# A change to a kernel

A Trainium2 kernel in Tile for eight cores. Each change is traced through the code before it is run; then its result is given, and at the end why.

## The inputs

From the reference program:

~~~python
D_MODEL = 1024
BATCH = 1
SEQ = 256
DEPTH = 1
HEAD_DIM = 128
H_DELTA = D_MODEL // HEAD_DIM
DK_DELTA = HEAD_DIM
DV_DELTA = HEAD_DIM
CONV_WIDTH = 4
CHUNK = 64
H_DIFF = D_MODEL // HEAD_DIM
DH_DIFF = HEAD_DIM // 2
DV_DIFF = HEAD_DIM
Q_BLOCK = 128
N_BUCKETS = 32
MAX_DISTANCE = 128
N_EXPERTS = 32
TOP_K = 4
D_FF = D_MODEL
SWIGLU_LIMIT = 7.0
SWIGLU_ALPHA = 1.702
EXPERT_BLOCK = 256
EPS = 1e-6
W_DELTA_QK = H_DELTA * DK_DELTA
W_DELTA_V = H_DELTA * DV_DELTA
W_DIFF_QK = H_DIFF * 2 * DH_DIFF
W_DIFF_V = H_DIFF * DV_DIFF
CONV_CH = 2 * W_DELTA_QK + W_DELTA_V
IN_SPLITS = (W_DELTA_QK, W_DELTA_QK, W_DELTA_V, W_DELTA_V, H_DELTA, H_DELTA,
             W_DIFF_QK, W_DIFF_QK, W_DIFF_V, D_MODEL, D_MODEL)
D_IN = sum(IN_SPLITS)
kernel_name = 'hybrid_gdn_diffattn_moe_block'
_drawn_inputs = setup_float32
def setup_float32(seed: int = 0) -> dict:
    key = jax.random.key(0)
    ks = jax.random.split(key, 24)
    def nrm(k, shape, scale):
        return scale * jax.random.normal(k, shape, jnp.float32)
    dt = jnp.exp(jax.random.uniform(ks[5], (DEPTH, H_DELTA), jnp.float32, math.log(1e-3), math.log(1e-1)))
    return {
        'x': nrm(ks[0], (BATCH, SEQ, D_MODEL), 1.0),
        'g_mix': 1.0 + nrm(ks[1], (DEPTH, D_MODEL), 0.02),
        'w_in': nrm(ks[2], (DEPTH, D_MODEL, D_IN), D_MODEL ** -0.5),
        'b_gate': nrm(ks[3], (DEPTH, 2, D_MODEL), 0.1),
        'conv_w': nrm(ks[4], (DEPTH, CONV_WIDTH, CONV_CH), CONV_WIDTH ** -0.5),
        'a_log': jnp.log(jax.random.uniform(ks[6], (DEPTH, H_DELTA), jnp.float32, 1.0, 16.0)),
        'dt_bias': dt + jnp.log(-jnp.expm1(-dt)),
        'g_delta_out': 1.0 + nrm(ks[7], (DEPTH, DV_DELTA), 0.02),
        'q_norm': 1.0 + nrm(ks[8], (DEPTH, DH_DIFF), 0.02),
        'k_norm': 1.0 + nrm(ks[9], (DEPTH, DH_DIFF), 0.02),
        'lambda_q1': nrm(ks[10], (DEPTH, DH_DIFF), 0.1),
        'lambda_k1': nrm(ks[11], (DEPTH, DH_DIFF), 0.1),
        'lambda_q2': nrm(ks[12], (DEPTH, DH_DIFF), 0.1),
        'lambda_k2': nrm(ks[13], (DEPTH, DH_DIFF), 0.1),
        'g_subln': 1.0 + nrm(ks[14], (DEPTH, DV_DIFF), 0.02),
        'rel_bias': nrm(ks[15], (N_BUCKETS, H_DIFF), 0.5),
        'w_o': nrm(ks[16], (DEPTH, D_MODEL, D_MODEL), D_MODEL ** -0.5),
        'g_ffn': 1.0 + nrm(ks[17], (DEPTH, D_MODEL), 0.02),
        'w_router': nrm(ks[18], (DEPTH, D_MODEL, N_EXPERTS), D_MODEL ** -0.5),
        'b_router': nrm(ks[19], (DEPTH, N_EXPERTS), 0.01),
        'w_up': nrm(ks[20], (DEPTH, N_EXPERTS, D_MODEL, 2 * D_FF), D_MODEL ** -0.5),
        'b_up': nrm(ks[21], (DEPTH, N_EXPERTS, 2 * D_FF), 0.02),
        'w_down': nrm(ks[22], (DEPTH, N_EXPERTS, D_FF, D_MODEL), D_FF ** -0.5),
        'b_down': nrm(ks[23], (DEPTH, N_EXPERTS, D_MODEL), 0.02),
    }
def setup_float32(seed=0):
    import zlib
    import numpy as np
    out = dict(_drawn_inputs(seed))
    spreads = {}
    factors = {'lambda_q1': 5.385, 'b_up': 5.65, 'b_down': 6.483, 'g_delta_out': 3.145}
    for name, (base, spread) in spreads.items():
        noise = np.random.default_rng([zlib.crc32(name.encode()), seed]).standard_normal(out[name].shape)
        drawn = base * np.exp(spread * noise) if base else spread * noise
        out[name] = __import__('jax').numpy.asarray(drawn.astype(out[name].dtype))
    for name, factor in factors.items():
        out[name] = (out[name] * factor).astype(out[name].dtype)
    return out
def setup_inputs():
    return {k: jnp.asarray(v).astype(jnp.bfloat16) for k, v in setup_float32(0).items()}
~~~

## The kernel

This version passes the check below. Parts that the changes do not touch are left out, as marked.

~~~python
from contextlib import ExitStack
import numpy as np
import ml_dtypes
import concourse.bass as bass
from concourse import mybir
BF = mybir.dt.bfloat16
HF = mybir.dt.float16
F32 = mybir.dt.float32
A = mybir.AluOpType
ACT = mybir.ActivationFunctionType
AX = mybir.AxisListType
ET = mybir.EngineType
EPS = 1e-6
ALL = [list(range(8))]
CAP = 64
# ... lines 16 to 33 left out
def _consts():
# ... lines 35 to 55 left out
    s4 = np.zeros((4, 2, 4, CAP), np.float32)
    for k in range(4):
        s4[k, 0, k, :] = 1
        s4[k, 1, k, :] = 2
    bf = ml_dtypes.bfloat16
    return _pack(keep), _pack(mixc), oh.astype(bf), s4.reshape(4, 8 * CAP).astype(bf), np.eye(128).astype(np.float16)
def kernel(tc, ins, outs):
    nc = tc.nc
    V, S, T, G, SP = nc.vector, nc.scalar, nc.tensor, nc.gpsimd, nc.sync
# ... lines 65 to 69 left out
    h_s4 = nc.inline_tensor(cs4, name="cst_s4")
    h_id = nc.inline_tensor(cid, name="cst_id")
    pid = nc.partition_id()
    def dep(a, b):
        tc.add_manual_dep(
            a.ins, b.ins.name,
# ... lines 76 to 86 stand in the diff
        ident = sb([128, 128], HF, "ident")
        identb = sb([128, 128], BF, "identb")
        xo = sb([32, 1024], BF, "xo")
        bup = sb([4, 2048], BF, "bup")
# ... lines 91 to 101 stand in the diff
        wrg = sb([128, 8, 32], F32, "wrg")
        br = sb([32, 32], BF, "br")
        mst = ExitStack()
        cur[0] = mst.enter_context(tc.sbuf_pool(name="mx", bufs=1))
        def ckc(n):
            a, b = koff[n]
            return CK[:, a:b]
        CM = sb([128, cm.shape[1]], HF, "CM")
# ... lines 110 to 125 stand in the diff
        for t in range(2):
            SP.dma_start(out=x_sb[:, t, :], in_=ins["x"][0, t * 128:(t + 1) * 128, :])
        S.dma_start(out=ident[:], in_=h_id[:])
        S.dma_start(out=rows[0:8, :], in_=ins["g_mix"].rearrange("o (k c) -> (o k) c", k=8))
# ... lines 130 to 144 stand in the diff
        SP.dma_start(out=wba[:], in_=w3[:, :, 4096:4112])
        for i in range(3, 9):
            load_wi(i)
        adt = sb([128, 2], BF, "adt")
        G.dma_start(out=adt[:, 0:1], in_=ins["a_log"][:, :].partition_broadcast(128)[:, 0, :])
        G.dma_start(out=adt[:, 1:2], in_=ins["dt_bias"][:, :].partition_broadcast(128)[:, 0, :])
        lmb = sb([128, 4, 64], BF, "lmb")
        rb = sb([32, 1], BF, "rb")
        G.dma_start(out=rb[:], in_=ins["rel_bias"][:, :])
        oh = sb([32, 384], BF, "oh")
        G.dma_start(out=oh[:], in_=h_oh[:])
        for i, n in enumerate(["lambda_q1", "lambda_q2", "lambda_k1", "lambda_k2"]):
            G.dma_start(out=lmb[:, i, :], in_=ins[n][:, :].partition_broadcast(128)[:, 0, :])
        wo = sb([128, 1024], BF, "wo")
        d = SP.dma_start(out=wo[:], in_=ins["w_o"][0])
        dep(d, chain[-3])
        chain.append(d)
        for t in range(2):
            G.dma_start(out=xo[t * 16:(t + 1) * 16, :], in_=ins["x"][0, bass.ds(pid * 16 + t * 128, 16), :])
        wr = sb([128, 8, 32], BF, "wr")
        G.dma_start(out=wr[:], in_=ins["w_router"][0].rearrange("(k p) e -> p k e", p=128))
        G.dma_start(out=br[:], in_=ins["b_router"][:, :].partition_broadcast(32)[:, 0, :])
        G.dma_start(out=bup[:], in_=ins["b_up"][0])
        G.dma_start(out=bdn[:], in_=ins["b_down"][0])
        G.dma_start(out=s4[:].rearrange("k a c -> k (a c)"), in_=h_s4[:])
        wu = [[[None] * 2 for _ in range(4)] for _ in range(4)]
        wd = [[None] * 4 for _ in range(4)]
        def bulk(e):
            src = ins["w_up"][0, e].rearrange("(h k p) c -> h p k c", p=128, k=4)
            for pr in range(2):
                for kh in range(2):
                    for b in range(2):
                        c = pr * 2 + b
                        w = wp.tile([128, 4, 512], BF, name=f"wu{e}_{c}_{kh}", tag="w")
                        d = SP.dma_start(out=w[:], in_=src[kh][:, :, c * 512:(c + 1) * 512])
                        dep(d, chain[-3])
                        chain.append(d)
                        wu[e][c][kh] = w
            for c in range(4):
                w = wp.tile([128, 2, 1024], BF, name=f"wd{e}_{c}", tag="w")
                d = SP.dma_start(out=w[:], in_=ins["w_down"][0, e, c * 256:(c + 1) * 256, :].rearrange("(k p) c -> p k c", p=128))
                dep(d, chain[-3])
                chain.append(d)
                wd[e][c] = w
        bulk(0)
        bulk(1)
        trif = sb([128, 256], F32, "trif")
        epsT = sb([128, 1], F32, "epsT")
        one1 = sb([1, 128], HF, "one1")
        xpad = sb([128, 3, 260], HF, "xpad")
# ... lines 195 to 206 stand in the diff
            S.activation(e, e, ACT.Exp, scale=-1.0)
            S.activation(e, e, ACT.Ln, bias=1.0)
            S.activation(e, e, ACT.Exp, scale=-1.0)
        def rsq(dst, src, scale):
            S.activation(dst, src, ACT.Ln, bias=epsT[:, 0:1], scale=scale)
# ... lines 212 to 295 stand in the diff
            ATm = sb([128, 7, 2, 128], HF, "ATm")
            for n in range(2):
                V.tensor_tensor(ATm[:, n], AT[:, 0:3:2, :], cc(f"m{n}").unsqueeze(1).to_broadcast([128, 2, 128]), A.mult)
            for n in range(3, 7):
                G.tensor_tensor(ATm[:, n], AT[:, 0:3:2, :], cc(f"m{n}").unsqueeze(1).to_broadcast([128, 2, 128]), A.mult)
            TTc, Tc = [None, None], [None, None]
            def ev(c, dst, src):
                if c == 0:
                    V.tensor_copy(dst, src)
                else:
                    S.copy(dst, src)
            for c in range(2):
                pP = bank([128, 128], F32, f"pP0{c}")
                T.matmul(pP[:], lhsT=ident[:], rhs=ident[:], start=True, stop=False)
                T.matmul(pP[:], lhsT=ATm[:, 0, c, :], rhs=ident[:], start=False, stop=True)
                TTc[c] = sb([128, 128], HF, f"TT0{c}", tag=f"TT{c}", bufs=2)
# ... lines 312 to 322 stand in the diff
                    pP = bank([128, 128], F32, f"pP{n}{c}")
                    T.matmul(pP[:], lhsT=ident[:], rhs=ident[:], start=True, stop=False)
# ... lines 325 to 341 stand in the diff
                    if n < 6:
                        T.matmul(p2[:, 0, :], lhsT=TTc[c][:], rhs=IP[c][:], start=True, stop=True)
                        Tc[c] = sb([128, 128], HF, f"T{n}{c}", tag=f"T{c}", bufs=2)
                    T.matmul(p2[:, 1, :], lhsT=IP[c][:], rhs=TTc[c][:], start=True, stop=True)
                    TTc[c] = sb([128, 128], HF, f"TT{n}{c}", tag=f"TT{c}", bufs=2)
                    if n < 6:
# ... lines 348 to 353 stand in the diff
            T.matmul(pw1[:, 0, :], lhsT=TTc[0][:], rhs=v2[:, 0, :], start=True, stop=True)
            T.matmul(pw1[:, 1, :], lhsT=nA[:], rhs=TTc[1][:], start=True, stop=True)
            S.copy(BT[:], pw1[:, 1, :])
            V.tensor_copy(ww[:, 0, :], pw1[:, 0, :])
            pw2 = bank([128, 128], F32, "pw2")
            T.matmul(pw2[:], lhsT=TTc[1][:], rhs=v2[:, 1, :], start=True, stop=False)
            yield
# ... lines 361 to 363 left out
            T.matmul(po[:], lhsT=ww[:, 0, :], rhs=QKT[:, 0:2, :], start=True, stop=False)
            yield
            T.matmul(po[:, 128:256], lhsT=ww[:, 1, :], rhs=QKT[:, 2, :], start=False, stop=True)
            so = sb([128, 256], BF, "so")
            S.activation(so[:], po[:], ACT.Square)
            og1 = sb([128, 256], F32, "og1")
            V.tensor_tensor(og1[:], po[:], G1[:], A.mult)
            yield
            pno = bank([128, 256], F32, "pno")
            T.matmul(pno[:], lhsT=ckc("ones"), rhs=so[:], start=True, stop=True)
            rno = sb([128, 256], F32, "rno")
            rsq(rno[:], pno[:], 1.0 / 128)
            yield
# ... lines 377 to 383 stand in the diff
                    T.matmul(px[:], lhsT=mixT[:, t * 128:(t + 1) * 128], rhs=wo[:, h * 512:(h + 1) * 512], start=True, stop=True)
                    if h == 0:
                        V.tensor_copy(part[:, t, h * 512:(h + 1) * 512], px[:])
                    else:
                        S.copy(part[:, t, h * 512:(h + 1) * 512], px[:])
            sh["part"] = part
        def decay():
            V.tensor_copy(trif[:, 0:128], cc("tri"))
            pba = bank([128, 2, 16], F32, "pba")
            for t in range(2):
                for k in range(8):
                    T.matmul(pba[:, t, :], lhsT=hT[:, k, t * 128:(t + 1) * 128], rhs=wba[:, k, :], start=(k == 0), stop=(k == 7))
            ba = sb([128, 2, 2], F32, "ba")
            for t in range(2):
                V.tensor_scalar(ba[:, t, :].unsqueeze(2), pba[:, t].rearrange("p (b h) -> p b h", b=2)[:, :, bass.ds(pid, 1)], rs[:, t:t + 1], None, A.mult)
# ... lines 399 to 405 left out
            V.tensor_scalar(av[:], ba[:, :, 1], adf[:, 1:2], None, A.add)
            V.tensor_scalar(beta[:], ba[:, :, 0], -40.0, None, A.max)
            S.activation(ab[:], av[:], ACT.Abs)
            S.activation(ab[:], ab[:], ACT.Exp, scale=-1.0)
            S.activation(ea[:], adf[:, 0:1], ACT.Exp)
            S.activation(ab[:], ab[:], ACT.Ln, bias=1.0)
            V.scalar_tensor_tensor(gg[:], av[:], 0.0, ab[:], A.max, A.add)
            V.tensor_scalar(gg[:], gg[:], ea[:, 0:1], -1.0, A.mult, A.mult)
            gb2 = sb([128, 2, 128], F32, "gb2")
            for t in range(2):
                V.tensor_copy(gb2[:, t, :], gg[:, t:t + 1].to_broadcast([128, 128]))
            yield
            sig(beta[:])
# ... lines 419 to 426 left out
            E = sb([128, 3, 128], F32, "E")
            sh["E"] = E
            V.tensor_scalar(E[:, 0:2, :].rearrange("p a b -> p (a b)"), pg[:, 0:256], gcc[:, 0:1], 0.0, A.subtract, A.min)
            V.tensor_scalar(E[:, 2, :], pg[:, 128:256], gcc[:, 1:2], 0.0, A.subtract, A.min)
            S.activation(E[:], E[:], ACT.Exp)
            yield
            V.scalar_tensor_tensor(E[:, 0, :], E[:, 0, :], beta[:, 0:1], cc("tri"), A.mult, A.mult)
            V.tensor_scalar(E[:, 1, :], E[:, 1, :], beta[:, 0:1], None, A.mult)
            V.scalar_tensor_tensor(E[:, 2, :], E[:, 2, :], beta[:, 1:2], cc("tri"), A.mult, A.mult)
            yield
        def side():
            pf = bank([1, 384], F32, "pf")
            T.matmul(pf[:], lhsT=rb[:], rhs=oh[:], start=True, stop=True)
            fb = sb([1, 384], HF, "fb")
            V.tensor_copy(fb[:], pf[:])
            V.memset(fb[:, 256:384], -60000.0)
            fd = nc.dram_tensor("fd_scratch", [1, 384], HF)
            fw = G.dma_start(out=fd[:, :], in_=fb[:])
# ... lines 445 to 457 stand in the diff
                yield
                proj(pd[:], slot, range(4, 8))
                V.tensor_tensor(qks[:, i, :], pd[:], rsb[:], A.mult)
                yield
            sqd = sb([128, 2, 256], BF, "sqd")
            S.activation(sqd[:], qks[:], ACT.Square)
# ... lines 464 to 470 stand in the diff
                V.scalar_tensor_tensor(qkd[:, i, :], qks[:, i, :], qkg[:, i:i + 1], rnd[:, i, :], A.mult, A.mult)
            yield
# ... lines 473 to 479 stand in the diff
            for t in range(2):
                S.activation(vd[:, t, :], pvd[:, t, :], ACT.Copy, scale=rs[:, t:t + 1])
            mx = sb([128, 2, 2], F32, "mx")
            zs = sb([128, 2, 2], F32, "zs")
            P1 = sb([128, 2, 384], F32, "P1", tag="s3")
            for m in range(2):
# ... lines 486 to 493 left out
                yield
                for t, sl in enumerate([slice(0, 128), slice(128, 384)]):
                    S.activation(P1[:, m, sl], pS[:, sl], ACT.Exp, bias=mx[:, m, t:t + 1], accum_out=zs[:, m, t:t + 1])
                yield
# ... lines 498 to 501 left out
            V.tensor_reduce(ld[:], lp[:], AX.X, A.add)
            S.activation(ld[:], ld[:], ACT.Exp)
            V.tensor_scalar(nlam[:], ld[:, 0:1], ld[:, 1:2], 0.2, A.subtract, A.add)
            V.reciprocal(zs[:], zs[:])
            V.tensor_scalar(zs[:, 1, :], zs[:, 1, :], nlam[:, 0:1], -1.0, A.mult, A.mult)
            yield
            at = sb([128, 384], HF, "at")
            for t, sl in enumerate([slice(0, 128), slice(128, 384)]):
                V.tensor_scalar(P1[:, 1, sl], P1[:, 1, sl], zs[:, 1, t:t + 1], None, A.mult)
                V.scalar_tensor_tensor(at[:, sl], P1[:, 0, sl], zs[:, 0, t:t + 1], P1[:, 1, sl], A.mult, A.add)
                yield
            pat = bank([128, 3, 128], HF, "pat")
# ... lines 514 to 522 left out
            S.activation(sod[:], pod[:], ACT.Square)
            yield
            pnod = bank([128, 256], F32, "pnod")
            T.matmul(pnod[:], lhsT=ckc("ones"), rhs=sod[:], start=True, stop=True)
            od = sb([128, 256], F32, "od")
            rod = sb([128, 256], F32, "rod")
            rsq(rod[:], pnod[:], 1.0 / 128)
            V.tensor_tensor(od[:], pod[:], rod[:], A.mult)
            sh["od"] = od
            yield
            za = sb([128, 256], F32, "za")
            sg = sb([128, 3, 256], F32, "sg", tag="s3")
            for q in range(3):
                pz = bank([128, 256], F32, f"pz{q}")
                proj(pz[:], 6 + q, range(0, 4))
                yield
                proj(pz[:], 6 + q, range(4, 8))
                if q == 0:
                    V.tensor_tensor(za[:], pz[:], rsb[:], A.mult)
                    V.tensor_scalar(sg[:, 0, :], za[:], -40.0, None, A.max)
                else:
                    V.tensor_tensor(sg[:, q, :], pz[:], rsb[:], A.mult)
                    V.tensor_scalar(sg[:, q, :], sg[:, q, :], rowT[:, 29 + q:30 + q], -40.0, A.add, A.max)
                yield
            sig(sg[:])
            yield
            V.scalar_tensor_tensor(za[:], za[:], rowT[:, 32:33], sg[:, 0, :], A.mult, A.mult)
            V.tensor_tensor(G1[:], za[:], sg[:, 1, :], A.mult)
# ... lines 551 to 573 stand in the diff
            c.wait_inc(c.sems[0], inc, acquire=[recv[:]])
        pxt = bank([128, 8, 2, 16], F32, "pxt")
        for k in range(8):
            T.matmul(pxt[:, k], lhsT=xo[:, k * 128:(k + 1) * 128], rhs=ident[0:32, 0:32], start=(k == 0), stop=False)
        for k in range(8):
            for t in range(2):
                T.matmul(pxt[:, k, t, :], lhsT=recv[:, t, k * 128:(k + 1) * 128], rhs=ckc("sel16"), start=False, stop=(k == 7 and t == 1))
# ... lines 581 to 587 stand in the diff
            T.matmul(pxr[h][:], lhsT=ident[0:32, 0:32], rhs=xo[:, sl], start=True, stop=False)
            for t in range(2):
                T.matmul(pxr[h][:], lhsT=ckc(f"selr{t}"), rhs=recv[:, t, sl], start=False, stop=(t == 1))
            S.activation(jr[:, sl], pxr[h][:], ACT.Square, accum_out=ssr[:, h:h + 1])
        rr = sb([32, 1], F32, "rr")
        V.tensor_scalar(rr[:], ssr[:, 0:1], ssr[:, 1:2], 1.0 / 1024, A.add, A.mult)
        S.activation(rr[:], rr[:], ACT.Ln, bias=epsT[0:32, 0:1])
        S.activation(rr[:], rr[:], ACT.Exp, scale=-0.5)
        plg = bank([32, 32], F32, "plg")
        for k in range(8):
            T.matmul(plg[:], lhsT=x2T[:, k, :], rhs=wrg[:, k, :], start=(k == 0), stop=(k == 7))
        lg = sb([32, 32], F32, "lg")
        V.scalar_tensor_tensor(lg[:], plg[:], rr[:, 0:1], br[:], A.mult, A.add)
# ... lines 601 to 608 left out
        S.activation(ex[:], lg[:], ACT.Exp, bias=nm[:, 0:1])
        S.activation(hrow[:, 512:1024], pxr[1][:], ACT.Copy, scale=rr[:, 0:1])
        V.tensor_tensor(lr[:], lr[:], lg[:], A.not_equal)
        esum = sb([32, 1], F32, "esum")
        V.scalar_tensor_tensor(ex[:], ex[:], 1.0, lr[:], A.mult, A.mult, accum_out=esum[:])
# ... lines 614 to 623 left out
        cur[0] = st.enter_context(tc.sbuf_pool(name="moe", bufs=1, reuse_waits="tile"))
        wl = sb([128, 2, 4], F32, "wl")
        for t in range(2):
            V.tensor_copy(wl[:, t, :], hgf[:, t, bass.ds(pid * 4 + 512, 4)])
        mk = sb([128, 2, 4], BF, "mk")
        V.tensor_scalar(mk[:], wl[:], 0.0, None, A.is_gt)
        ppos = bank([128, 2, 4], F32, "ppos")
        T.matmul(ppos[:, 0, :], lhsT=ckc("su"), rhs=mk[:, 0, :], start=True, stop=True)
        T.matmul(ppos[:, 1, :], lhsT=ckc("ones"), rhs=mk[:, 0, :], start=True, stop=False)
        T.matmul(ppos[:, 1, :], lhsT=ckc("su"), rhs=mk[:, 1, :], start=False, stop=True)
        posm = sb([128, 2, 4], F32, "posm")
        V.scalar_tensor_tensor(posm[:], ppos[:], 1.0, mk[:], A.add, A.mult)
        Pm = sb([128, 2, 4, CAP], BF, "Pm")
        Pw = sb([128, 2, 4, 2, CAP], BF, "Pw")
        for t in range(2):
            for e in range(4):
                V.tensor_scalar(Pm[:, t, e, :], ckc("iota"), posm[:, t, e:e + 1], None, A.is_equal)
        xsT = sb([128, 8, 4, CAP], BF, "xsT")
        for k in range(8):
# ... lines 643 to 710 stand in the diff
            c.wait_inc(c.sems[0], inc, acquire=[recv2[:]])
        orow = sb([32, 1024], BF, "orow")
        for h in range(2):
            sl = slice(h * 512, (h + 1) * 512)
            pr2 = bank([32, 512], F32, f"pr2{h}")
            for t in range(2):
                T.matmul(pr2[:], lhsT=ckc(f"selr{t}"), rhs=recv2[:, t, sl], start=(t == 0), stop=(t == 1))
            V.tensor_tensor(orow[:, sl], pr2[:], x2r[:, sl], A.add)
        with tc.collective(replica_groups=ALL, shared_outs=[og[:]], sems=1) as c:
            inc = c.remote_dma_broadcast_einops(og[:], orow[:], remote_sem=c.sems[0],
                                                repeat="R (t p) f -> S (R p) t f", sizes={"p": 16})
            c.wait_inc(c.sems[0], inc, acquire=[og[:]])
        for t in range(2):
            (SP if t == 0 else S).dma_start(out=out[0, t * 128:(t + 1) * 128, :], in_=og[:, t, :])
~~~

## The check

Each version is built for the chip and then run in the instruction-level simulator with its race detector on. The run must end, and the outputs must be finite and agree with the reference within bounds. A version can fail by a data race, a semaphore race, a deadlock, NaN or inf, wrong values, a read of memory that it has not written, or a refusal by the build. The simulator fills memory that was never written with NaN and refuses most reads of bytes that still belong to an earlier tile. Tile gives a tile its slot at its first write; tiles of one tag take their slots in the order in which the code first writes them, while other ready work may be reordered; a deadlock over slots is found when the kernel is built.

## Change 1, to the kernel above

~~~diff
--- before.py
+++ after.py
@@ -76,11 +76,13 @@
             mybir.DependencyInfo(mybir.DependencyClass.Sync, mybir.DependencyReason.DATA), reason="order")
     with ExitStack() as st:
         cp = st.enter_context(tc.sbuf_pool(name="cp", bufs=1))
-        wp = st.enter_context(tc.sbuf_pool(name="wp", bufs=22))
+        wp = st.enter_context(tc.sbuf_pool(name="wp", bufs=30))
         cur = [cp]
         ps = st.enter_context(tc.psum_pool(name="ps", bufs=1))
         def sb(shape, dt, name, tag=None, bufs=None):
             return cur[0].tile(shape, dt, name=name, tag=tag or name, bufs=bufs)
+        def big(shape, dt, name):
+            return wp.tile(shape, dt, name=name, tag="w")
         def bank(shape, dt, name, tag="b", bufs=8):
             return ps.tile(shape, dt, name=name, tag=tag, bufs=bufs)
         CK = sb([128, ck.shape[1]], HF, "CK")
@@ -91,11 +93,8 @@
         bdn = sb([4, 1024], BF, "bdn")
         s4 = sb([4, 8, CAP], BF, "s4")
         rowT = sb([128, 40], F32, "rowT")
-        recv = sb([128, 2, 1024], HF, "recv")
         hgf = sb([128, 2, 544], F32, "hgf")
         hg = hgf[:].rearrange("p t f -> p (t f)").bitcast(BF).rearrange("p (t f) -> p t f", t=2)
-        recv2 = sb([128, 2, 1024], BF, "recv2")
-        og = sb([128, 2, 1024], BF, "og")
         x2r = sb([32, 1024], F32, "x2r")
         hrowf = sb([32, 544], F32, "hrowf")
         hrow = hrowf[:].bitcast(BF)
@@ -110,16 +109,18 @@
         def cc(n):
             a, b = moff[n]
             return CM[:, a:b]
-        x_sb = sb([128, 2, 1024], BF, "x_sb", tag="x4")
-        rows = sb([34, 128], BF, "rows")
-        wi = sb([128, 9, 8, 128], BF, "wi")
-        offs = [0, 1024, 2048, 5136, 4112, 6160, 3072, 7184, 8208]
+        x_sb = big([128, 2, 1024], BF, "x_sb")
+        rows = sb([8, 128], BF, "rows")
+        rowsB = sb([26, 128], BF, "rowsB")
+        wib = [big([128, 2, 8, 128], BF, f"wi{i}") for i in range(5)]
+        wi = [wib[i // 2][:, i % 2] for i in range(9)]
+        offs = [1024, 0, 2048, 5136, 4112, 6160, 3072, 7184, 8208]
         w3 = ins["w_in"][0].rearrange("(k p) c -> p k c", p=128)
         wba = sb([128, 8, 16], BF, "wba")
         cw = ins["conv_w"][0]
         chain = []
         def load_wi(i):
-            d = SP.dma_start(out=wi[:, i], in_=w3[:, :, bass.ds(pid * 128 + offs[i], 128)])
+            d = SP.dma_start(out=wi[i], in_=w3[:, :, bass.ds(pid * 128 + offs[i], 128)])
             if len(chain) >= 3:
                 dep(d, chain[-3])
             chain.append(d)
@@ -130,15 +131,15 @@
         S.preload_act_table_set("natural_log_exp_and_others")
         load_wi(0)
         load_wi(1)
-        G.dma_start(out=rows[8:16, :], in_=ins["g_ffn"].rearrange("o (k c) -> (o k) c", k=8))
-        for g in range(3):
-            G.dma_start(out=rows[18 + 4 * g:22 + 4 * g, :], in_=cw[:, bass.ds(pid * 128 + g * 1024, 128)])
+        for g in (1, 0, 2):
+            G.dma_start(out=rowsB[4 * g:4 + 4 * g, :], in_=cw[:, bass.ds(pid * 128 + g * 1024, 128)])
+        G.dma_start(out=rowsB[12:20, :], in_=ins["g_ffn"].rearrange("o (k c) -> (o k) c", k=8))
         for i, n in enumerate(["q_norm", "k_norm"]):
             for m in range(2):
-                G.dma_start(out=rows[16 + i:17 + i, m * 64:(m + 1) * 64], in_=ins[n][:, :])
-        G.dma_start(out=rows[30:32, :], in_=ins["b_gate"][0, :, bass.ds(pid * 128, 128)])
-        G.dma_start(out=rows[32:33, :], in_=ins["g_delta_out"][:, :])
-        G.dma_start(out=rows[33:34, :], in_=ins["g_subln"][:, :])
+                G.dma_start(out=rowsB[20 + i:21 + i, m * 64:(m + 1) * 64], in_=ins[n][:, :])
+        G.dma_start(out=rowsB[22:24, :], in_=ins["b_gate"][0, :, bass.ds(pid * 128, 128)])
+        G.dma_start(out=rowsB[24:25, :], in_=ins["g_delta_out"][:, :])
+        G.dma_start(out=rowsB[25:26, :], in_=ins["g_subln"][:, :])
         G.dma_start(out=CM[:], in_=h_m[:])
         G.dma_start(out=CK[:], in_=h_k[:])
         load_wi(2)
@@ -195,12 +196,12 @@
         ident2 = sb([128, 2, 128], HF, "ident2")
         dg = sb([128, 12, 128], HF, "dg")
         qkg = sb([128, 2], F32, "qkg")
-        hT = sb([128, 8, 256], HF, "hT")
+        hT = big([128, 8, 256], HF, "hT")
         ss = sb([128, 2], F32, "ss")
         rs = sb([128, 2], F32, "rs")
         rsd = sb([128, 2, 128], F32, "rsd")
         rsb = sb([128, 256], F32, "rsb")
-        jk = sb([128, 1024], BF, "jk", tag="f2", bufs=4)
+        jk = sb([128, 1024], BF, "jk", tag="f2", bufs=3)
         G1 = sb([128, 256], F32, "G1")
         G2 = sb([128, 256], F32, "G2")
         def sig(e):
@@ -212,84 +213,139 @@
             S.activation(dst, dst, ACT.Exp, scale=-0.5)
         def proj(dst, i, ks=range(8)):
             for k in ks:
-                T.matmul(dst, lhsT=wi[:, i, k, :], rhs=hT[:, k, :], start=(k == 0), stop=(k == 7))
+                T.matmul(dst, lhsT=wi[i][:, k, :], rhs=hT[:, k, :], start=(k == 0), stop=(k == 7))
         sh = {}
+        idf = sb([128, 128], F32, "idf")
+        def conv(g):
+            pc = bank([128, 256], F32, f"pc{g}")
+            for j in range(4):
+                T.matmul(pc[:], lhsT=dg[:, g * 4 + j, :], rhs=xpad[:, g, j:j + 256], start=(j == 0), stop=(j == 3))
+            return pc
+        def silu_a(g, pc):
+            th = sb([128, 256], F32, f"th{g}")
+            V.tensor_scalar(th[:], pc[:], -40.0, None, A.max)
+            S.activation(th[:], th[:], ACT.Exp, scale=-1.0)
+            sh[f"th{g}"] = th
+        def l2(src, dst, n):
+            sq = sb([128, 256], BF, f"sq{n}")
+            S.activation(sq[:], src[:], ACT.Square)
+            pn = bank([128, 256], F32, f"pn{n}")
+            T.matmul(pn[:], lhsT=ckc("ones"), rhs=sq[:], start=True, stop=True)
+            yield
+            rn = sb([128, 256], F32, f"rn{n}")
+            rsq(rn[:], pn[:], 1.0)
+            yield
+            V.tensor_tensor(dst[:], src[:], rn[:], A.mult)
+        def qv():
+            V.tensor_tensor(xpad[:, 0, 3:259], sh["pjq"][:], rsb[:], A.mult)
+            pc = conv(0)
+            yield
+            silu_a(0, pc)
+            yield
+            th = sh["th0"]
+            S.activation(th[:], th[:], ACT.Ln, bias=1.0)
+            S.activation(th[:], th[:], ACT.Exp, scale=-1.0)
+            yield
+            sq_ = sb([128, 256], F32, "sq_")
+            V.tensor_tensor(sq_[:], th[:], pc[:], A.mult)
+            yield
+            qn = sb([128, 256], HF, "qn")
+            yield from l2(sq_, qn, "q")
+            yield
+            pkq = bank([128, 3, 128], F32, "pkq")
+            kn = sh["kn"]
+            T.matmul(pkq[:, 0:2, :], lhsT=kn[:, 0:128], rhs=qn[:], start=True, stop=True)
+            T.matmul(pkq[:, 2, :], lhsT=kn[:, 128:256], rhs=qn[:, 128:256], start=True, stop=True)
+            yield
+            QKT = sb([128, 3, 128], HF, "QKT")
+            V.scalar_tensor_tensor(QKT[:], pkq[:], 128 ** -0.5, sh["E"][:], A.mult, A.mult)
+            sh["QKT"] = QKT
+            yield
+            pj = bank([128, 256], F32, "pjv")
+            proj(pj[:], 2)
+            yield
+            V.tensor_tensor(xpad[:, 2, 3:259], pj[:], rsb[:], A.mult)
+            pc = conv(2)
+            yield
+            silu_a(2, pc)
+            yield
+            th = sh["th2"]
+            S.activation(th[:], th[:], ACT.Ln, bias=1.0)
+            S.activation(th[:], th[:], ACT.Exp, scale=-1.0)
+            yield
+            sv = sb([128, 256], HF, "sv")
+            V.tensor_tensor(sv[:], th[:], pc[:], A.mult)
+            yield
+            v2 = sb([128, 2, 128], HF, "v2")
+            nA = sb([128, 128], HF, "nA")
+            pv = bank([128, 3, 128], HF, "pv")
+            for t in range(2):
+                T.transpose(out=pv[:, t, :], in_=sv[:, t * 128:(t + 1) * 128], identity=ident[:])
+            T.transpose(out=pv[:, 2, :], in_=sh["AT"][:, 1, :], identity=ident[:])
+            yield
+            V.tensor_copy(v2[:], pv[:, 0:2, :])
+            S.activation(nA[:], pv[:, 2, :], ACT.Copy, scale=-1.0)
+            sh["v2"], sh["nA"] = v2, nA
+            yield
         def main():
             V.memset(epsT[:], EPS)
             V.memset(trif[:, 128:256], 1.0)
             V.memset(xpad[:, :, 0:3], 0.0)
             V.memset(one1[:], 1.0)
             V.tensor_copy(identb[:], ident[:])
+            V.tensor_copy(idf[:], ident[:])
             pr = bank([128, 34], BF, "pr")
-            T.transpose(out=pr[:, 0:8], in_=rows[0:8, :], identity=identb[0:8, 0:8])
+            T.transpose(out=pr[:, 0:8], in_=rows[:], identity=identb[0:8, 0:8])
             V.tensor_copy(rowT[:, 0:8], pr[:, 0:8])
             pT = [bank([128, 4, 256], BF, f"pT{kk}") for kk in range(2)]
             for t in range(2):
                 for k in range(8):
                     T.transpose(out=pT[k // 4][:, k % 4, t * 128:(t + 1) * 128], in_=x_sb[:, t, k * 128:(k + 1) * 128], identity=identb[:])
-            S.activation(jk[:], x_sb[:, 0, :], ACT.Square, accum_out=ss[:, 0:1])
+            for t in range(2):
+                S.activation(jk[:], x_sb[:, t, :], ACT.Square, accum_out=ss[:, t:t + 1])
             for k in range(8):
                 gk = rowT[:, k:k + 1]
-                if k % 2 == 0:
+                if k not in (3, 6):
                     V.tensor_scalar(hT[:, k, :], pT[k // 4][:, k % 4, :], gk, None, A.mult)
                 else:
                     S.activation(hT[:, k, :], pT[k // 4][:, k % 4, :], ACT.Copy, scale=gk)
-            S.activation(jk[:], x_sb[:, 1, :], ACT.Square, accum_out=ss[:, 1:2])
             rsq(rs[:], ss[:], 1.0 / 1024)
-            idf = sb([128, 128], F32, "idf")
-            V.tensor_copy(idf[:], ident[:])
             for t in range(2):
                 V.tensor_scalar(rsd[:, t, :], idf[:], rs[:, t:t + 1], None, A.mult)
-            pqk = [bank([128, 256], F32, f"pj{g}") for g in range(3)]
-            proj(pqk[0][:], 0)
+            pj = bank([128, 256], F32, "pjk")
+            proj(pj[:], 0)
             prs = bank([128, 256], F32, "prs")
             T.matmul(prs[:], lhsT=trif[:, 128:256], rhs=rsd[:].rearrange("p a b -> p (a b)"), start=True, stop=True)
-            V.tensor_copy(rsb[:], prs[:])
-            yield
-            pr2 = bank([128, 34], BF, "pr2")
-            T.transpose(out=pr2[:], in_=rows[:], identity=identb[0:34, 0:34])
-            V.tensor_copy(rowT[:, 8:34], pr2[:, 8:34])
-            proj(pqk[1][:], 1)
-            V.tensor_tensor(xpad[:, 0, 3:259], pqk[0][:], rsb[:], A.mult)
-            for j in range(12):
-                (V if j < 8 else G).tensor_scalar(dg[:, j, :], ident[:], rowT[:, 18 + j:19 + j], None, A.mult)
-            V.tensor_tensor(xpad[:, 1, 3:259], pqk[1][:], rsb[:], A.mult)
-            pc = bank([128, 2, 256], F32, "pcqk")
-            for g in range(2):
-                for j in range(4):
-                    T.matmul(pc[:, g, :], lhsT=dg[:, g * 4 + j, :], rhs=xpad[:, g, j:j + 256], start=(j == 0), stop=(j == 3))
-            th = sb([128, 2, 256], F32, "th", tag="f2", bufs=4)
-            V.tensor_scalar(th[:], pc[:], -40.0, None, A.max)
-            proj(pqk[2][:], 2)
-            V.tensor_tensor(xpad[:, 2, 3:259], pqk[2][:], rsb[:], A.mult)
-            sig(th[:])
-            yield
-            pcv = bank([128, 256], F32, "pcv")
-            for j in range(4):
-                T.matmul(pcv[:], lhsT=dg[:, 8 + j, :], rhs=xpad[:, 2, j:j + 256], start=(j == 0), stop=(j == 3))
-            thv = sb([128, 256], F32, "thv")
-            V.tensor_scalar(thv[:], pcv[:], -40.0, None, A.max)
-            sqk = sb([128, 2, 256], F32, "sqk", tag="f2", bufs=4)
-            V.tensor_tensor(sqk[:], th[:], pc[:], A.mult)
-            yield
-            sq = sb([128, 2, 256], BF, "sq")
-            S.activation(sq[:], sqk[:], ACT.Square)
-            pn = bank([128, 2, 256], F32, "pn")
-            T.matmul(pn[:], lhsT=ckc("ones"), rhs=sq[:], start=True, stop=True)
-            yield
-            rn = sb([128, 2, 256], F32, "rn", tag="f2", bufs=4)
-            rsq(rn[:], pn[:], 1.0)
-            yield
-            qkn = sb([128, 2, 256], HF, "qkn")
-            V.tensor_tensor(qkn[:], sqk[:], rn[:], A.mult)
-            qn, kn = qkn[:, 0, :], qkn[:, 1, :]
-            sig(thv[:])
+            S.copy(rsb[:], prs[:])
+            pjq = bank([128, 256], F32, "pjq")
+            proj(pjq[:], 1)
+            sh["pjq"] = pjq
+            V.tensor_tensor(xpad[:, 1, 3:259], pj[:], rsb[:], A.mult)
+            prB = bank([128, 26], BF, "prB")
+            T.transpose(out=prB[:], in_=rowsB[:], identity=identb[0:26, 0:26])
+            V.tensor_copy(rowT[:, 8:34], prB[:])
+            for j in (4, 5, 6, 7):
+                V.tensor_scalar(dg[:, j, :], ident[:], rowT[:, 8 + j:9 + j], None, A.mult)
+            for j in (0, 1, 2, 3, 8, 9, 10, 11):
+                G.tensor_scalar(dg[:, j, :], ident[:], rowT[:, 8 + j:9 + j], None, A.mult)
+            sk = sb([128, 256], F32, "sk")
+            pc = conv(1)
+            silu_a(1, pc)
+            yield
+            S_ = sh["th1"]
+            S.activation(S_[:], S_[:], ACT.Ln, bias=1.0)
+            S.activation(S_[:], S_[:], ACT.Exp, scale=-1.0)
+            yield
+            V.tensor_tensor(sk[:], S_[:], pc[:], A.mult)
+            yield
+            kn_t = sb([128, 256], HF, "kn_t")
+            for _ in l2(sk, kn_t, "k"):
+                yield
+            sh["kn"] = kn_t
+            kn = kn_t
             pkk = bank([128, 3, 128], F32, "pkk")
-            T.matmul(pkk[:, 0:2, :], lhsT=kn[:, 0:128], rhs=kn, start=True, stop=True)
+            T.matmul(pkk[:, 0:2, :], lhsT=kn[:, 0:128], rhs=kn[:], start=True, stop=True)
             T.matmul(pkk[:, 2, :], lhsT=kn[:, 128:256], rhs=kn[:, 128:256], start=True, stop=True)
-            pkq = bank([128, 3, 128], F32, "pkq")
-            T.matmul(pkq[:, 0:2, :], lhsT=kn[:, 0:128], rhs=qn, start=True, stop=True)
-            T.matmul(pkq[:, 2, :], lhsT=kn[:, 128:256], rhs=qn[:, 128:256], start=True, stop=True)
             E = sh["E"]
             AT = sb([128, 3, 128], HF, "AT")
             V.tensor_tensor(AT[:], pkk[:], E[:], A.mult)
@@ -312,11 +368,8 @@
                 V.tensor_tensor(TTc[c][:], ident[:], ATm[:, 0, c, :], A.add)
                 Tc[c] = sb([128, 128], HF, f"T0{c}", tag=f"T{c}", bufs=2)
                 ev(c, Tc[c][:], pP[:])
-            QKT = sb([128, 3, 128], HF, "QKT")
             V.tensor_tensor(ATm[:, 2], AT[:, 0:3:2, :], cc("m2").unsqueeze(1).to_broadcast([128, 2, 128]), A.mult)
-            v2 = sb([128, 2, 128], HF, "v2")
-            sv = sb([128, 256], HF, "sv")
-            nA = sb([128, 128], HF, "nA")
+            sh["AT"] = AT
             for n in range(1, 7):
                 IP = [None, None]
                 for c in range(2):
@@ -325,17 +378,6 @@
                     T.matmul(pP[:], lhsT=ATm[:, n, c, :], rhs=Tc[c][:], start=False, stop=True)
                     IP[c] = sb([128, 128], HF, f"IP{n}{c}", tag=f"IP{c}", bufs=2)
                     ev(c, IP[c][:], pP[:])
-                if n == 1:
-                    V.scalar_tensor_tensor(QKT[:], pkq[:], 128 ** -0.5, E[:], A.mult, A.mult)
-                elif n == 2:
-                    V.tensor_tensor(sv[:], thv[:], pcv[:], A.mult)
-                elif n == 3:
-                    pv = bank([128, 3, 128], HF, "pv")
-                    for t in range(2):
-                        T.transpose(out=pv[:, t, :], in_=sv[:, t * 128:(t + 1) * 128], identity=ident[:])
-                    T.transpose(out=pv[:, 2, :], in_=AT[:, 1, :], identity=ident[:])
-                    V.tensor_copy(v2[:], pv[:, 0:2, :])
-                    S.activation(nA[:], pv[:, 2, :], ACT.Copy, scale=-1.0)
                 yield
                 for c in range(2):
                     p2 = bank([128, 2, 128], F32, f"pT{n}{c}")
@@ -348,6 +390,7 @@
                         ev(c, Tc[c][:], p2[:, 0, :])
                     ev(c, TTc[c][:], p2[:, 1, :])
                 yield
+            v2, nA, QKT = sh["v2"], sh["nA"], sh["QKT"]
             ww = sb([128, 2, 128], HF, "ww")
             BT = sb([128, 128], HF, "BT")
             pw1 = bank([128, 2, 128], F32, "pw1")
@@ -377,7 +420,7 @@
             V.tensor_tensor(og1[:], og1[:], rno[:], A.mult)
             mixT = sb([128, 256], HF, "mixT")
             V.tensor_tensor(mixT[:], og1[:], sh["od"][:], A.add)
-            part = sb([128, 2, 1024], HF, "part", tag="x4")
+            part = big([128, 2, 1024], HF, "part")
             for t in range(2):
                 for h in range(2):
                     px = bank([128, 512], F32, f"px{t}{h}")
@@ -445,13 +488,13 @@
             Hk = sb([128, 256], HF, "Hk")
             fr = G.dma_start(out=Hk[:], in_=bass.AP(fd, 0, [[1, 128], [1, 256]]))
             dep(fr, fw)
-            V.tensor_scalar(qkg[:, 0:1], rowT[:, 16:17], 0.125, None, A.mult)
-            V.tensor_copy(qkg[:, 1:2], rowT[:, 17:18])
+            V.tensor_scalar(qkg[:, 0:1], rowT[:, 28:29], 0.125, None, A.mult)
+            V.tensor_copy(qkg[:, 1:2], rowT[:, 29:30])
             gs8 = sb([128, 1], F32, "gs8")
             V.tensor_scalar(gs8[:], rowT[:, 33:34], 0.8, None, A.mult)
             yield
             qkd = sb([128, 2, 256], HF, "qkd")
-            qks = sb([128, 2, 256], F32, "qks", tag="f2", bufs=4)
+            qks = sb([128, 2, 256], F32, "qks", tag="f2", bufs=3)
             for i, slot in enumerate([4, 3]):
                 pd = bank([128, 256], F32, f"pd{i}")
                 proj(pd[:], slot, range(0, 4))
@@ -464,7 +507,7 @@
             pnd = bank([128, 2, 256], F32, "pnd")
             T.matmul(pnd[:], lhsT=cc("bd"), rhs=sqd[:], start=True, stop=True)
             yield
-            rnd = sb([128, 2, 256], F32, "rnd", tag="f2", bufs=4)
+            rnd = sb([128, 2, 256], F32, "rnd", tag="f2", bufs=3)
             rsq(rnd[:], pnd[:], 1.0 / 64)
             yield
             for i in range(2):
@@ -473,7 +516,7 @@
             pvd = bank([128, 2, 128], F32, "pvd")
             for t in range(2):
                 for k in range(8):
-                    T.matmul(pvd[:, t, :], lhsT=hT[:, k, t * 128:(t + 1) * 128], rhs=wi[:, 5, k, :], start=(k == 0), stop=(k == 7))
+                    T.matmul(pvd[:, t, :], lhsT=hT[:, k, t * 128:(t + 1) * 128], rhs=wi[5][:, k, :], start=(k == 0), stop=(k == 7))
                 if t == 0:
                     yield
             vd = sb([128, 2, 128], HF, "vd")
@@ -551,23 +594,28 @@
             V.scalar_tensor_tensor(od[:], od[:], gs8[:, 0:1], sg[:, 2, :], A.mult, A.mult)
             yield
         with tc.manual_schedule(engines={ET.PE, ET.DVE, ET.Activation}):
-            m, dcy, sd = main(), decay(), side()
+            m, dcy, sd, qq = main(), decay(), side(), qv()
             next(m)
+            for _ in range(3):
+                next(dcy)
+                next(m)
+            next(qq)
+            for _ in dcy:
+                pass
             next(m)
-            next(dcy, None)
-            next(m)
-            next(dcy, None)
-            next(m)
-            next(dcy, None)
-            next(dcy, None)
-            next(m)
-            next(sd, None)
+            next(qq)
+            next(sd)
+            import itertools
+            fill = itertools.chain(qq, sd)
             for _ in m:
-                next(sd, None)
-                next(sd, None)
-                next(sd, None)
+                for _ in range(3):
+                    next(fill, None)
+            for _ in fill:
+                raise AssertionError("side work left")
         part = sh["part"]
-        G.tensor_tensor(wrg[:], wr[:], rowT[:, 8:16].unsqueeze(2).to_broadcast([128, 8, 32]), A.mult)
+        bulk(2)
+        G.tensor_tensor(wrg[:], wr[:], rowT[:, 20:28].unsqueeze(2).to_broadcast([128, 8, 32]), A.mult)
+        recv = big([128, 2, 1024], HF, "recv")
         with tc.collective(replica_groups=ALL, shared_outs=[recv[:]], sems=1) as c:
             inc = c.remote_dma_broadcast_einops(recv[:], part[:], remote_sem=c.sems[0],
                                                 rearrange="R (S p) t f -> S (R p) t f", sizes={"p": 16})
@@ -581,7 +629,7 @@
         x2T = sb([128, 8, 32], F32, "x2T")
         V.tensor_copy(x2T[:], pxt[:].rearrange("p k t q -> p k (t q)"))
         ssr = sb([32, 2], F32, "ssr")
-        jr = sb([32, 1024], BF, "jr", tag="f2", bufs=4)
+        jr = sb([32, 1024], BF, "jr", tag="f2", bufs=3)
         pxr = [bank([32, 512], F32, f"pxr{h}") for h in range(2)]
         for h in range(2):
             sl = slice(h * 512, (h + 1) * 512)
@@ -643,68 +691,90 @@
             pgx = bank([128, 4 * CAP], F32, f"pgx{k}")
             for t in range(2):
                 T.matmul(pgx[:], lhsT=hg[:, t, k * 128:(k + 1) * 128], rhs=Pm[:, t], start=(t == 0), stop=(t == 1))
-            gk = rowT[:, 8 + k:9 + k]
+            gk = rowT[:, 20 + k:21 + k]
             if k % 2 == 0:
                 V.tensor_scalar(xsT[:, k], pgx[:], gk, None, A.mult)
             else:
                 S.activation(xsT[:, k], pgx[:], ACT.Copy, scale=gk)
-        for t in range(2):
+        part2 = sb([128, 2, 1024], BF, "part2")
+        PwT = sb([128, 4, 256], BF, "PwT")
+        def combine_weights():
+            for t in range(2):
+                for e in range(4):
+                    V.tensor_scalar(Pw[:, t, e], ckc("iota").unsqueeze(1).to_broadcast([128, 2, CAP]), posm[:, t, e:e + 1],
+                                    wl[:, t, e:e + 1], A.is_equal, A.mult)
+            pPw = bank([128, 4, 256], BF, "pPw")
             for e in range(4):
-                for dd in range(2):
-                    G.tensor_scalar(Pw[:, t, e, dd, :], ckc("iota"), posm[:, t, e:e + 1], wl[:, t, e:e + 1], A.is_equal, A.mult)
-        pPw = bank([128, 4, 256], BF, "pPw")
-        for e in range(4):
-            for t in range(2):
-                T.transpose(out=pPw[:, e, t * 128:(t + 1) * 128], in_=Pw[:, t, e, :, :].rearrange("p a b -> p (a b)"), identity=identb[:])
-        PwT = sb([128, 4, 256], BF, "PwT")
-        S.copy(PwT[:], pPw[:])
-        part2 = sb([128, 2, 1024], BF, "part2")
+                for t in range(2):
+                    T.transpose(out=pPw[:, e, t * 128:(t + 1) * 128], in_=Pw[:, t, e, :, :].rearrange("p a b -> p (a b)"), identity=identb[:])
+            S.copy(PwT[:], pPw[:])
         acc = [[None] * 2 for _ in range(2)]
-        for e in range(4):
-            actT = sb([128, 4, 128], BF, f"actT{e}", tag="actT", bufs=2)
-            for pr in range(2):
-                pu = bank([128, 512], F32, f"pu{e}{pr}")
+        actT, acs, yes = {}, {}, {}
+        def up(e, pr):
+            if pr == 0:
+                actT[e] = sb([128, 4, 128], BF, f"actT{e}", tag="actT", bufs=2)
+            pu = bank([128, 512], F32, f"pu{e}{pr}")
+            for b in range(2):
+                cb = pr * 2 + b
+                T.matmul(pu[b * 64:b * 64 + 64, :], lhsT=s4[:, e, :], rhs=bup[:, cb * 512:(cb + 1) * 512], start=True, stop=False)
+            for k in range(8):
                 for b in range(2):
-                    cb = pr * 2 + b
-                    T.matmul(pu[b * 64:b * 64 + 64, :], lhsT=s4[:, e, :], rhs=bup[:, cb * 512:(cb + 1) * 512], start=True, stop=False)
-                for k in range(8):
-                    for b in range(2):
-                        T.matmul(pu[b * 64:b * 64 + 64, :], lhsT=xsT[:, k, e, :], rhs=wu[e][pr * 2 + b][k // 4][:, k % 4, :],
-                                 start=False, stop=(k == 7))
-                gm = sb([128, 256], F32, f"gm{e}{pr}", tag="gm", bufs=2)
-                lc = sb([128, 256], F32, f"lc{e}{pr}", tag="lc", bufs=2)
-                tg = sb([128, 256], F32, f"tg{e}{pr}", tag="tg", bufs=2)
-                ac = sb([128, 256], BF, f"ac{e}{pr}", tag="ac", bufs=2)
-                V.tensor_scalar(gm[:], pu[:, 0::2], 7.0, None, A.min)
-                S.activation(tg[:], gm[:], ACT.Tanh, scale=0.851)
-                V.tensor_scalar(lc[:], pu[:, 1::2], -7.0, 7.0, A.max, A.min)
-                V.scalar_tensor_tensor(lc[:], lc[:], 1.0, gm[:], A.add, A.mult)
-                V.scalar_tensor_tensor(ac[:], tg[:], 1.0, lc[:], A.add, A.mult)
-                pat = bank([128, 2, 128], BF, f"paT{e}{pr}")
-                for j in range(2):
-                    T.transpose(out=pat[:, j, :], in_=ac[:, j * 128:(j + 1) * 128], identity=identb[:])
-                V.tensor_copy(actT[:, pr * 2:pr * 2 + 2, :], pat[:])
+                    T.matmul(pu[b * 64:b * 64 + 64, :], lhsT=xsT[:, k, e, :], rhs=wu[e][pr * 2 + b][k // 4][:, k % 4, :],
+                             start=False, stop=(k == 7))
+            gm = sb([128, 256], F32, f"gm{e}{pr}", tag="gm", bufs=2)
+            lc = sb([128, 256], F32, f"lc{e}{pr}", tag="lc", bufs=2)
+            tg = sb([128, 256], F32, f"tg{e}{pr}", tag="tg", bufs=2)
+            ac = sb([128, 256], BF, f"ac{e}{pr}", tag="ac", bufs=2)
+            V.tensor_scalar(gm[:], pu[:, 0::2], 7.0, None, A.min)
+            S.activation(tg[:], gm[:], ACT.Tanh, scale=0.851)
+            V.tensor_scalar(lc[:], pu[:, 1::2], -7.0, 7.0, A.max, A.min)
+            V.scalar_tensor_tensor(lc[:], lc[:], 1.0, gm[:], A.add, A.mult)
+            V.scalar_tensor_tensor(ac[:], tg[:], 1.0, lc[:], A.add, A.mult)
+            acs[e, pr] = ac
+        def tr(e, pr):
+            pat = bank([128, 2, 128], BF, f"paT{e}{pr}")
+            for j in range(2):
+                T.transpose(out=pat[:, j, :], in_=acs[e, pr][:, j * 128:(j + 1) * 128], identity=identb[:])
+            V.tensor_copy(actT[e][:, pr * 2:pr * 2 + 2, :], pat[:])
+        def down(e):
             py = bank([128, 512], F32, f"py{e}")
             for b in range(2):
                 T.matmul(py[b * 64:b * 64 + 64, :], lhsT=s4[:, 4 + e, :], rhs=bdn[:, b * 512:(b + 1) * 512], start=True, stop=False)
             for kt in range(8):
                 pr, hh, j = kt // 4, (kt // 2) % 2, kt % 2
+                if kt == 4:
+                    tr(e, 1)
                 for b in range(2):
-                    T.matmul(py[b * 64:b * 64 + 64, :], lhsT=actT[:, pr * 2 + j, hh * 64:hh * 64 + 64],
+                    T.matmul(py[b * 64:b * 64 + 64, :], lhsT=actT[e][:, pr * 2 + j, hh * 64:hh * 64 + 64],
                              rhs=wd[e][kt // 2][:, kt % 2, b * 512:(b + 1) * 512], start=False, stop=(kt == 7))
             ye = sb([128, 512], BF, f"ye{e}", tag="ye", bufs=2)
             S.activation(ye[:], py[:], ACT.Copy, scale=0.5)
+            yes[e] = ye
+        acc = [[None] * 2 for _ in range(2)]
+        def comb(e):
             for t in range(2):
                 for b in range(2):
                     if e == 0:
                         acc[t][b] = bank([128, 512], F32, f"acc{t}{b}")
-                    T.matmul(acc[t][b][:], lhsT=PwT[b * 64:b * 64 + 64, e, t * 128:(t + 1) * 128], rhs=ye[b * 64:b * 64 + 64, :],
+                    T.matmul(acc[t][b][:], lhsT=PwT[b * 64:b * 64 + 64, e, t * 128:(t + 1) * 128], rhs=yes[e][b * 64:b * 64 + 64, :],
                              start=(e == 0), stop=(e == 3))
-            if e < 2:
-                bulk(e + 2)
+        with tc.manual_schedule(engines={ET.PE, ET.DVE, ET.Activation}):
+            for e in range(4):
+                up(e, 0)
+                if e == 0:
+                    combine_weights()
+                    bulk(3)
+                else:
+                    comb(e - 1)
+                up(e, 1)
+                tr(e, 0)
+                down(e)
+            comb(3)
         for t in range(2):
             V.tensor_copy(part2[:, t, 0:512], acc[t][0][:])
             S.copy(part2[:, t, 512:1024], acc[t][1][:])
+        recv2 = sb([128, 2, 1024], BF, "recv2")
+        og = sb([128, 2, 1024], BF, "og")
         with tc.collective(replica_groups=ALL, shared_outs=[recv2[:]], sems=1) as c:
             inc = c.remote_dma_broadcast_einops(recv2[:], part2[:], remote_sem=c.sems[0],
                                                 rearrange="R (S p) t f -> S (R p) t f", sizes={"p": 16})
~~~

### Trace

1. The diff, in order:
 - Pool `wp` goes from 22 to 30 slots, and `big` takes tag "w" from it.
 - `recv`, `recv2` and `og` leave `cp`. `x_sb`, the weights `wib[0..4]`, `hT`, `part` and `recv` become "w" tiles.
 - `offs` entries 0 and 1 swap. `rows` splits into `rows` (8) and `rowsB` (26), which renumbers `rowT` columns.
 - `f2` drops to 3 buffers. Both squares of `x_sb` move ahead of the `hT` writes.
 - `conv`, `silu_a`, `l2` and `qv()` split q and v work out of `main`. The generator schedule is rewritten.
 - `bulk(2)` moves in front of the first collective, and `recv = big(...)` follows it.
 - The MoE loop becomes `up`, `tr`, `down`, `comb` under a manual schedule, with `bulk(3)` after `up(0, 0)`. `recv2` and `og` come from the last pool.

2. Sizes. A "w" slot holds `[128, 4, 512]` BF, 4096 bytes. `[128,2,1024]` in BF or HF, `[128,2,8,128]` BF and `[128,8,256]` HF are also 4096. `wp` grows by 8 × 4096 = 32768. Three 4096-byte tiles leave `cp` (12288). The mixing pool loses `wi` 18432, `x4` 4096, `hT` 4096 and one `f2` buffer 2048, and gains about 6 KiB of split tiles (`th0`-`th2`, `sk`, `sq_`, `rnq`, `rnk` and others). The mixing phase comes out near its old size. The total cannot be formed because lines are left out.

3. Row columns. `rowsB[4 * g:4 + 4 * g]` puts conv taps at `rowsB` 0-11, hence `rowT` 8-19, and `dg` reads `8 + j`. `g_ffn` is 12-19, read as `rowT[:, 20:28]` and `20 + k`. The q and k norms land in 28 and 29, `b_gate` in 30 and 31 (read as `29 + q` for q = 1, 2), `g_delta_out` in 32 and `g_subln` in 33. Every reader matches.

4. The q/k swap. `offs[0] = 1024` is k. `proj(pj[:], 0)` feeds `xpad[:, 1, ...]`, and `conv(1)` uses `dg` 4-7, the k taps. `pjq` uses slot 1, offset 0, and feeds `xpad[:, 0]`. The roles agree.

5. Is `sh` filled before it is read? Three rounds bring `main` to the first yield in `l2`. Then `decay` drains, so `E` exists before `AT`. In the loop's first trip `main` sets `sh["kn"]` and then `sh["AT"]`, before any further `qv` step. `qv` has 16 yields, two spent before the loop, so 14 steps at three per trip are done within five trips. `main` reads `sh["v2"]` after twelve yields of the n loop. The order holds. Part of `side` is left out, so its exact count against the assertion cannot be formed; the visible yields leave roughly 43 fill steps for about 51 chances.

6. Slots of tag "w", by first write:
 - `x_sb` is 1. `wib[0..4]` are 2-6 (the last through `load_wi(8)`).
 - `bulk(0)` writes 2 × 2 × 2 = 8 `wu` tiles and 4 `wd` tiles, so 7-18.
 - `bulk(1)` writes 12 more, 19-30. All 30 slots are taken.
 - `hT` is 31, first written in `main`.

7. Can `hT` obtain a slot? It needs one of the thirty. The 16 transposes of `x_sb` and both `S.activation(jk[:], x_sb[:, t, :], ACT.Square, ...)` now stand before `V.tensor_scalar(hT[:, k, :], ...)`. Nothing later reads `x_sb`, so its slot is released without any need for `hT`. That closes by the moved squares.

8. `part` is 32. `wib[0]` was last read by `proj(pjq[:], 1)` near the start, long before, so `part` takes a released slot. By the end of `main` and `side`, `wib[1..4]` and `hT` are read out too: their last readers are the projections for slots 2-8 and `pvd`.

9. State before `bulk(2)`: `bulk(0)` holds 12 slots, `bulk(1)` 12 and `part` 1, which makes 25. Five are free or will be: those of `wib[1..4]` and `hT`.

10. `bulk(2)` now stands ahead of the collective. Its 12 tiles are numbers 33-44.
 - Trips 1-5 (`wu2_0_0`, `wu2_1_0`, `wu2_0_1`, `wu2_1_1`, `wu2_2_0`) take the five slots.
 - Trip 6 (`wu2_3_0`) needs another. `part` can give one, but only after its last reader, `c.remote_dma_broadcast_einops(recv[:], part[:], ...)`, which writes `recv`. Otherwise a tile of `bulk(0)` or `bulk(1)` must be released.
 - Even with the slot of `part`, trips 7-12 have nothing but `bulk(0)` tiles to wait for.

11. When is a `bulk(0)` tile released? The readers of `wu[0][..]` are the matmuls in `up(0, pr)`, with `lhsT=xsT[:, k, e, :]`. `xsT` comes from `pgx`, out of `hg` and `Pm`. `Pm` depends on `posm` and `wl`, from `hgf`, the gathered routing data. The routing comes from `lg`, from `plg`, from `x2T`, from `pxt`, whose matmuls read `recv[:, t, ...]`. The first release of `wu[0]` therefore lies behind the arrival of `recv`. `wd[0]` lies later still, in `down(0)`.

12. Where does `recv` stand? It is also tag "w": `recv = big([128, 2, 1024], HF, "recv")`. Creating it reserves nothing; its first write stands after `bulk(2)`, so it is number 45. First writes of one tag keep code order, so `recv` gets no slot before 33-44 have theirs. Tile 38 waits for `part` or for `bulk(0)`; `part` waits for the broadcast, which waits for the slot of `recv`; `bulk(0)` waits for `up(0, 0)`, which waits for data in `recv`. The cycle is closed. Other ready work may be reordered, but that does not let `recv` overtake tiles of its own tag.

13. Does the count leave a way out? The live set would have to fit 12 (`bulk(0)`) + 12 (`bulk(1)`) + 1 (`part`) + 12 (`bulk(2)`) + 1 (`recv`) = 38 slots, against 30. In the old code `recv` lay in `cp` and `bulk(2)` came after expert 0's matmuls, so no weight load stood between the collective and a slot. The shortage is eight slots and no timing changes it.

14. Remaining places, briefly.
 - In the MoE loop `comb(e - 1)` reads `yes[e-1]` after `down(e - 1)`, and `PwT` is written by `combine_weights()` in trip 0. `acc` takes four banks from trip 1. `pu`, `paT` and `py` rotate over the other four, and each is read out before `comb` is next needed.
 - `Pw` now uses V with SBUF operands and `[P,1]` scalars, which is legal; GpSimd, which the Trainium skill's PSUM page bars from PSUM, receives the SBUF `dg` work.
 - `tr(e, 1)` inside `down` precedes kt = 4, the first read of `actT` columns 2-3.

15. Weighing. The row mapping, the generator order and the `hT` slot hold. The slot cycle among `bulk(2)`, `recv` and `bulk(0)` is certain on every schedule that keeps one tag's first writes in order. It is met while slots are assigned, before anything is simulated. The forecast is a deadlock over the "w" slots, found when the kernel is built.

Verdict before the run: it deadlocks (chance of passing: 9 in 100).

### Result

The version deadlocked.

~~~text
concourse.bass_interp.DeadlockException: Deadlock detected!
Tile wu2_3_0_837 (needed by I-838, InstDMACopy from kernel.py::180) is waiting for a slot of tag 'w' of pool 'wp' (bufs=30); all of that tag's slots are held by part_813, wd0_0_202, wd0_1_204, wd0_2_206, wd0_3_208, wd1_0_226, wd1_1_228, wd1_2_230, wd1_3_232, wu0_0_0_186, wu0_0_1_190, wu0_1_0_188, wu0_1_1_192, wu0_2_0_194, wu0_2_1_198, wu0_3_0_196, wu0_3_1_200, wu1_0_0_210, wu1_0_1_214, wu1_1_0_212, wu1_1_1_216, wu1_2_0_218, wu1_2_1_222, wu1_3_0_220, wu1_3_1_224, wu2_0_0_827, wu2_0_1_831, wu2_1_0_829, wu2_1_1_833, wu2_2_0_835.
If the tiles on a line above must be live at the same time, raise bufs= for their tag or give some of them another tag.
Core 0, ins I-840, InstDMACopy from kernel.py::180 deadlocked waiting for instruction I-838, InstDMACopy from kernel.py::180 to start in instruction I-840
Core 0, ins I-842, InstDMACopy from kernel.py::180 deadlocked waiting for instruction I-840, InstDMACopy from kernel.py::180 to start in instruction I-842
Core 0, ins I-844, InstDMACopy from kernel.py::186 deadlocked waiting for instruction I-838, InstDMACopy from kernel.py::180 to complete in instruction I-844
Core 0, ins I-844, InstDMACopy from kernel.py::186 deadlocked waiting for instruction I-842, InstDMACopy from kernel.py::180 to start in instruction I-844
Core 0, ins I-846, InstDMACopy from kernel.py::186 deadlocked waiting for instruction I-844, InstDMACopy from kernel.py::186 to start in instruction I-846
Core 0, ins I-848, InstDMACopy from kernel.py::186 deadlocked waiting for instruction I-846, InstDMACopy from kernel.py::186 to start in instruction I-848
Core 0, ins I-850, InstDMACopy from kernel.py::186 deadlocked waiting for instruction I-848, InstDMACopy from concourse/kernel
~~~

## Trying a fix

Steps 10 and 12 found it: `wu2_3_0` is trip 6, and the message's 30 holders are `part`, 24 tiles of experts 0 and 1, and five of `bulk(2)`. `recv` must get its slot first, so `bulk(2)` belongs after the broadcast; `bulk(3)` precedes no other "w" allocation.

~~~diff
--- before.py
+++ after.py
@@ -614,5 +614,4 @@
                 raise AssertionError("side work left")
         part = sh["part"]
-        bulk(2)
         G.tensor_tensor(wrg[:], wr[:], rowT[:, 20:28].unsqueeze(2).to_broadcast([128, 8, 32]), A.mult)
         recv = big([128, 2, 1024], HF, "recv")
@@ -621,4 +620,5 @@
                                                 rearrange="R (S p) t f -> S (R p) t f", sizes={"p": 16})
             c.wait_inc(c.sems[0], inc, acquire=[recv[:]])
+        bulk(2)
         pxt = bank([128, 8, 2, 16], F32, "pxt")
         for k in range(8):
~~~

`recv` becomes number 33 and takes one of the five free slots. `bulk(2)` then gets four, those of `part` and `recv`, and six of `bulk(0)`; `bulk(3)` gets six more of `bulk(0)` and six of `bulk(1)`. All those releases precede the readers of the new tiles. The new risk is `recv` in a reused slot, which peers must not write early; the MoE order, unbuilt so far, may hide a second fault. A pass is likelier. Chance of passing: 77 in 100.

The patched version passed the check.

The pass confirms the cycle and the order that breaks it; the patched version was not run on a chip. The patch cures the fault. "`recv` must get its slot first" is too strict: with tag "w", `recv` needs one of the five free slots, so up to four loads of `bulk(2)` could stand ahead of the broadcast. A tag of its own would also break the cycle, if SBUF has room for it. The first of these was not run. It gives up the change's place for `bulk(2)` ahead of the first collective: its loads now stand behind the broadcast in code order.

## Why change 1 failed

The deciding rule is Tile's slot order: tiles of one tag are first written in code order, so a receive buffer cannot overtake loads of its own tag. With the broadcast first, the later loads can wait for slots that it, the readers of `recv` and expert 0 release. Before the change `recv` lay in `cp`, and `bulk(e + 2)` followed expert `e`'s matmuls.

On a chip. The build stops while the instructions are being ordered, so no program exists and nothing reaches a chip.

The trace in hindsight. The forecast of a deadlock at the build was right, and steps 10 to 12 decided it.

Step 1 says that both squares of `x_sb` move ahead of the `hT` writes. Only the second moves; the first already stood there.

Step 5 miscounts the visible yields: 14 of `qv` and 25 of `side` make 39 fill steps, not roughly 43, and the 16 visible trips of `main` give 48 chances, not about 51. The forecast did not rest on those two numbers. The step left the assertion count open because part of `side` is left out; the build passed that point, which settles it.

The 38 slots of step 13 are needed only in the order of change 1. The patched version passes with 30, because its broadcast no longer waits for all of `bulk(2)`.

To carry over. When weight prefetches move ahead of a collective and its receive buffer shares their tag, count the live tiles at that point and check that neither the receive buffer nor a load placed before its first write needs that collective to free its slot.
